# A change to a kernel

A Trainium2 kernel in raw Bass. Each change is traced through the code before it is run; then its result is given, and at the end why.

## The inputs

From the reference program:

~~~python
D_MODEL = 1024
BATCH = 1
SEQ = 256
DEPTH = 2
N_A_LAYERS = DEPTH // 2
N_B_LAYERS = DEPTH - N_A_LAYERS
N_DENSE = (DEPTH + 1) // 2
N_MOE = DEPTH // 2
RMS_EPS = 1e-6
A_HEADS = 4
A_INNER = D_MODEL
A_HEAD_DIM = A_INNER // A_HEADS
A_CONV = 4
A_CHUNK = 64
B_HEADS = 16
B_HEAD_DIM = D_MODEL // B_HEADS
B_KV_GROUPS = 4
B_REP = B_HEADS // B_KV_GROUPS
CMP_LEN = 32
CMP_STRIDE = 16
CMP_HIDDEN = 256
SEL_BLOCK = 64
SEL_TOPN = 16
WINDOW = 512
NSA_Q_BLOCK = 32
FORCED_SCORE = 1e4
FFN_DENSE = 2816
N_EXPERTS = 8
TOP_K = 2
FFN_EXPERT = 3584
FFN_TOKEN_BLOCK = 128
kernel_name = "yoco_mlstm_nsa_moe_block"
_drawn_inputs = setup_inputs
def setup_inputs(seed: int = 0) -> dict:
    key = jax.random.key(seed)
    ks = jax.random.split(key, 24)
    f32 = jnp.float32
    def nrm(k, shape, s):
        return jax.random.normal(k, shape, f32) * s
    D = D_MODEL
    HD = B_HEADS * B_HEAD_DIM
    GD = B_KV_GROUPS * B_HEAD_DIM
    i_bias = nrm(ks[4], (N_A_LAYERS, A_HEADS), 0.1)
    f_bias = jnp.linspace(3.0, 6.0, A_HEADS, dtype=f32)[None, :] + nrm(ks[5], (N_A_LAYERS, A_HEADS), 0.1)
    return {
        "x": nrm(ks[0], (BATCH, SEQ, D), 1.0),
        "norm_mix": 1.0 + nrm(ks[1], (DEPTH, D), 0.02),
        "norm_ffn": 1.0 + nrm(ks[2], (DEPTH, D), 0.02),
        "a_w_in": nrm(ks[3], (N_A_LAYERS, D, 4 * A_INNER + 2 * A_HEADS), D ** -0.5),
        "a_b_gate": jnp.concatenate([i_bias, f_bias], axis=-1),
        "a_conv": nrm(ks[6], (N_A_LAYERS, A_CONV, 2 * A_INNER), A_CONV ** -0.5),
        "a_norm_h": 1.0 + nrm(ks[7], (N_A_LAYERS, A_INNER), 0.02),
        "a_w_out": nrm(ks[8], (N_A_LAYERS, A_INNER, D), A_INNER ** -0.5),
        "norm_kv": 1.0 + nrm(ks[9], (D,), 0.02),
        "b_w_kv": nrm(ks[10], (D, 6 * GD), D ** -0.5),
        "b_cmp_pos": nrm(ks[11], (CMP_LEN, 2, B_HEAD_DIM), 0.02),
        "b_cmp_w1": nrm(ks[12], (2, CMP_LEN * B_HEAD_DIM, CMP_HIDDEN), (CMP_LEN * B_HEAD_DIM) ** -0.5),
        "b_cmp_w2": nrm(ks[13], (2, CMP_HIDDEN, B_HEAD_DIM), CMP_HIDDEN ** -0.5),
        "b_w_q": nrm(ks[14], (N_B_LAYERS, D, HD + 3 * B_HEADS), D ** -0.5),
        "b_b_gate": nrm(ks[15], (N_B_LAYERS, 3 * B_HEADS), 0.02),
        "b_w_out": nrm(ks[16], (N_B_LAYERS, HD, D), HD ** -0.5),
        "f_w_gu": nrm(ks[17], (N_DENSE, D, 2 * FFN_DENSE), D ** -0.5),
        "f_w_down": nrm(ks[18], (N_DENSE, FFN_DENSE, D), FFN_DENSE ** -0.5),
        "m_router": nrm(ks[19], (N_MOE, D, N_EXPERTS), D ** -0.5),
        "m_w_gu": nrm(ks[20], (N_MOE, N_EXPERTS, D, 2 * FFN_EXPERT), D ** -0.5),
        "m_w_down": nrm(ks[21], (N_MOE, N_EXPERTS, FFN_EXPERT, D), FFN_EXPERT ** -0.5),
        "norm_final": 1.0 + nrm(ks[22], (D,), 0.02),
    }
def setup_inputs(seed=0):
    import zlib
    import numpy as np
    out = dict(_drawn_inputs(seed))
    spreads = {}
    factors = {'norm_kv': 2.724, 'b_cmp_pos': 3.321, 'b_b_gate': 5.025, 'norm_final': 2.824}
    for name, (base, spread) in spreads.items():
        noise = np.random.default_rng([zlib.crc32(name.encode()), seed]).standard_normal(out[name].shape)
        drawn = base * np.exp(spread * noise) if base else spread * noise
        out[name] = __import__('jax').numpy.asarray(drawn.astype(out[name].dtype))
    for name, factor in factors.items():
        out[name] = (out[name] * factor).astype(out[name].dtype)
    return out
~~~

## The kernel

This version passes the check below. Parts that the changes do not touch are left out, as marked.

~~~python
import concourse.bass as bass
from concourse import mybir
from contextlib import ExitStack
P = 128
D, T = 1024, 256
NT, KD = T // P, D // P
HA, DA = 4, 256
HB, DB, G, R = 16, 64, 4, 4
NC_, CL, CS = 15, 32, 16
CH = 256
FD, NE, FE = 2816, 8, 3584
EPS = 1e-6
# ... lines 13 to 35 left out
C_END = C_WS + KD * WS
def trunk(nc, x, packed, wts, moe, norm_ffn1, norm_final, out):
# ... lines 38 to 51 left out
    w_hi, _ = sb("w_hi", [P, SPLIT, SLOT], FR)
    w_lo, _ = sb("w_lo", [P, RAW, SLOT], FR, raw_at)
    xs, _ = sb("xs", [P, NT, D])
    xn, xn_at = sb("xn", [P, NT, D])
    ht_hi, ht_at = sb("ht_hi", [P, KD, T], FR)
    ht_lo, _ = sb("ht_lo", [P, KD, T], FR)
    at_hi, a0 = sb("at_hi", [P, 22 * T], FR)
    at_lo, _ = sb("at_lo", [P, 22 * T], FR)
    arena_end = edge[0]
    sg, sg_at = sb("sg", [P, NT, 512])
    av, _ = sb("av", [P, NT, 512])
    pk, pk_at = sb("pk", [P, C_END])
    ws_hi, _ = sb("ws_hi", [P, KD, WS + NE], FR)
    ws_lo, _ = sb("ws_lo", [P, KD, WS], FR)
    ident, _ = sb("ident", [P, P])
    tri_mask, tri_at = sb("tri_mask", [P, T])
    small, small_at = sb("small", [P, 512])
    sel_oh, _ = sb("sel_oh", [P, NT, P], FR)
    slot_iota, _ = sb("slot_iota", [P, P])
    rows, _ = sb("rows", [4, 8, T], F32, sg_at)
    o = a0
    qk, _ = sb("qk", [P, 16, T], F32, o); o += 16 * T * 4
    va, _ = sb("va", [P, NT, HA, DA + 1], F32, o); o += NT * HA * (DA + 1) * 4
    og, _ = sb("og", [P, NT, D], F32, o); o += NT * D * 4
    wd, _ = sb("wd", [P, HA, 384], F32, o); o += HA * 384 * 4
    pd, _ = sb("pd", [P, 2, 384], F32, o); o += 2 * 384 * 4
    nsel, _ = sb("nsel", [4, HA, P], F32, o); o += HA * P * 4
    assert o <= arena_end
    o = a0
    kt, _ = sb("kt", [P, 2, G, T], F32, o); o += 2 * G * T * 4
    vv, _ = sb("vv", [P, NT, 2, G * DB], F32, o); o += NT * 2 * G * DB * 4
    qt, _ = sb("qt", [P, 8, T], F32, o); o += 8 * T * 4
    ct_at = o
    ct, _ = sb("ct", [P, 2, G, T], F32, o); o += 2 * G * T * 4
    xf_at = o
    xf, _ = sb("xf", [P, XW], F32, o); o += (XW * 4 + 31) // 32 * 32
    hidt, _ = sb("hidt", [P, 2, 2, G * NC_], F32, o); o += 4 * G * NC_ * 4
    vbd, _ = sb("vbd", [P, G, R * DB], F32, o); o += G * R * DB * 4
    dat, _ = sb("dat", [P, NT, T], F32, o); o += NT * T * 4
    att, _ = sb("att", [P, 2, 2, 32], F32, o); o += 128 * 4
    gat, _ = sb("gat", [P, NT, 48], F32, o); o += 96 * 4
    coef, _ = sb("coef", [P, 2, 32], F32, o); o += 64 * 4
    assert o <= arena_end, (o, arena_end)
    xc_hi, _ = sb("xc_hi", [P, XW], FR, ct_at)
    xc_lo, _ = sb("xc_lo", [P, XW], FR, sg_at)
    hid, _ = sb("hid", [G * NC_, 2, CH], F32, small_at)
    sc, _ = sb("sc", [P, SC, 512], F32, xf_at)
    ptg = [sb("pt_even", [P, 4, R, P], F32, sg_at)[0], sb("pt_odd", [P, 4, R, P], F32, ct_at)[0]]
    pc, _ = sb("pc", [P, HB, 32], F32, small_at)
    hg_hi, _ = sb("hg_hi", [P, NT, D], FR, a0 + 28 * P * 4)
    hg_lo, _ = sb("hg_lo", [P, NT, D], FR, a0 + 22 * T * 4 + 28 * P * 4)
    junk, _ = sb("junk", [P, NT, D], F32, a0)
    pct, _ = sb("pct", [P, NT, 512], F32, xn_at)
    rows_g, _ = sb("rows_g", [P, D], F32, xn_at)
    y_hi, _ = sb("y_hi", [P, D], FR, xn_at)
    y_lo, _ = sb("y_lo", [P, D], FR, xn_at + D * 4)
    g1b, _ = sb("g1b", [P, D], F32, sg_at)
    gfb, _ = sb("gfb", [P, D], F32, ht_at)
    dcb, dcb_at = sb("dcb", [P, NT, HB, NC_])
    cval, _ = sb("cval", [P, NT, NC_])
    ones, _ = sb("ones", [P, P])
    tri1, _ = sb("tri1", [P, P])
    tri8, _ = sb("tri8", [P, NE, NE])
    at_b, hk_at = sb("at_b", [P, 28 * P], FR)
    selt, _ = sb("selt", [P, 2, 2 * P], FR)
    gcol, _ = sb("gcol", [P, 2])
    hk_hi, _ = sb("hk_hi", [P, KD, T], FR, hk_at)
    hk_lo, _ = sb("hk_lo", [P, KD, T], FR, hk_at + KD * T * 4)
    assert KD * T * 8 <= (28 + 4) * P * 4
    iot, _ = sb("iot", [P, NE])
    tab, _ = sb("tab", [1, 32], I32)
    posj, _ = sb("posj", [P, NT, COLS])
    gatej, _ = sb("gatej", [P, NT, COLS])
    consts, _ = sb("consts", [P, 4])
    stats, _ = sb("stats", [P, 64])
    cmx, _ = sb("cmx", [P, 2, HB])
    kc, _ = sb("kc", [P, G, 48])
    big8, _ = sb("big8", [P, 2, NT * NE * NE], F32, dcb_at)
    lgt, _ = sb("lgt", [P, NT, P], F32, dcb_at)
    rt, _ = sb("rt", [P, 16, NT * NE])
    picks, _ = sb("picks", [P, 12, NE], F32, dcb_at)
    pwork, _ = sb("pwork", [P, NT, 8, NE], F32, dcb_at + 12 * NE * 4)
    sgt, _ = sb("sgt", [P, 2, 4 * CAP_B], F32, pk_at)
    avt, _ = sb("avt", [P, 2, 4 * CAP_B], F32, pk_at + 8 * CAP_B * 4)
    fold, _ = sb("fold", [P, CAP_B], F32, tri_at)
    assert edge[0] <= nc.sbuf_usable_end, edge[0]
    B = [ctx.enter_context(nc.psum_tensor(f"bank{i}", [P, 512], F32)) for i in range(8)]
# ... lines 139 to 149 left out
    s_sq, s_rstd, s_xn = sem("squares_summed"), sem("rstd_ready"), sem("xn_ready")
    s_xt, s_hth, s_htl = sem("transposed"), sem("ht_hi_ready"), sem("ht_lo_ready")
# ... lines 152 to 166 left out
    s_w2, s_kc = sem("compressed"), sem("compressed_copied")
# ... lines 168 to 187 left out
    FF0, DN0, KV0, W10, VV0, BO0, N0 = 20, 42, 53, 59, 65, 67, 71
# ... lines 189 to 218 left out
    def _(sp):
# ... lines 220 to 257 left out
        for n in range(4):
# ... lines 259 to 261 left out
            sp.dma_start(out[0, t * P:(t + 1) * P, w], xn[:, t, w]).then_inc(s_out, 16)
        sp.wait_ge(s_out, 16 * 4)
    @block.gpsimd
    def _(pool):
# ... lines 266 to 271 left out
        step(g.memset(ident[:], 0.0))
        step(g.affine_select(out=ident[:], in_=ident[:], compare_op=ALU.not_equal, fill=1.0, base=0,
# ... lines 274 to 348 left out
    def _(act):
        a = nc.scalar.activation
        done = [0]
        def split_to(m):
            while done[0] <= min(m, N0 - 1 + TURN):
                n = done[0]
                act.wait_ge(landed[n % RAW], 16 * (n // RAW + 1))
                if n >= SPLIT:
                    act.wait_ge(s_used, n - SPLIT + 1)
                a(w_hi[:, n % SPLIT, :], raw[:, n % RAW, :], ACT.Copy).then_inc(s_hi, 1)
                done[0] += 1
# ... lines 360 to 367 left out
        def square(i, t, updates=None, dst=xn):
# ... lines 369 to 373 left out
        def squares(i, updates=None, dst=xn):
            for t in range(NT):
                square(i, t, updates, dst)
        def tile_high(t, gain, base, banks, pairs=range(4)):
            for b in pairs:
                act.wait_ge(s_xt, base + 4 * t + b + 1)
# ... lines 380 to 383 left out
        def ht_high(p, gain, base, dst=ht_hi, banks=(0, 1, 2, 3)):
            for b in range(4):
                act.wait_ge(s_xt, base + b + 1)
# ... lines 387 to 392 left out
        split_to(0)
        act.wait_ge(s_pk, 16)
        ht_high(0, 0, 0)
        a(ws_hi[:, :, 0:WS], pk[:, C_WS:C_END].rearrange("p (k n) -> p k n", k=KD), ACT.Copy).then_inc(s_wshi, 1)
# ... lines 397 to 406 left out
        for s in range(8):
            split_to(s + AHEAD)
# ... lines 409 to 417 left out
        split_to(V0 + AHEAD)
# ... lines 419 to 423 left out
        for c in range(2):
            split_to(V0 + 2 * c + 1 + AHEAD)
# ... lines 426 to 433 left out
        def head_out(h):
            act.wait_ge(s_den, h + 1)
            for t in range(NT):
                a(xn[:, t, h * DA:(h + 1) * DA], num_banks(h)[t][:, 0:DA], ACT.Copy,
                  scale=stats[:, 52 + t:53 + t]).then_inc(s_hs, 1)
            for t in range(NT):
                act.wait_ge(s_hs, 2 * h + t + 1)
                col = 36 + 4 * (h // 2) + 2 * (h % 2) + t
                a(wd[:, h, 0:DA], xn[:, t, h * DA:(h + 1) * DA], ACT.Square,
                  accum_out=stats[:, col:col + 1]).then_inc(s_hq, 1)
                act.wait_ge(s_hq, 2 * h + t + 1)
        for h in range(HA):
            if h == 3:
                head_out(3)
            split_to(O0 + h + AHEAD)
# ... lines 449 to 452 left out
        split_to(WO0 + AHEAD - 1)
# ... lines 454 to 456 left out
        split_to(FF0 + 1)
# ... lines 458 to 460 left out
        split_to(FF0 + 2)
        tile_high(1, 2, 12, (4, 5, 6, 7), (2, 3))
        square(1, 1, 0)
        def act_high(bank, dst, n):
            act.wait_ge(s_tp, n)
            a(dst, bank, ACT.Copy).then_inc(s_tph, 1)
        def dense_high(c):
            for b in range(2 if c < 5 else 1):
                act_high(B[4 + b][:, :], at_hi[:, (4 * c + 2 * b) * T:(4 * c + 2 * b + 2) * T], 2 * c + b + 1)
        for c in range(6):
            n = FF0 + 4 * c
            width = 512 if c < 5 else 256
            split_to(n + (1 if c < 5 else 0) + AHEAD)
# ... lines 474 to 481 left out
            split_to(n + (3 if c < 5 else 1) + AHEAD)
        dense_high(5)
        split_to(KV0 - 1 + AHEAD)
# ... lines 485 to 487 left out
        for i in range(4):
            split_to(KV0 + i + AHEAD)
            act.wait_ge(s_used, KV0 + i + 1)
            bank = B[4 + i % 2]
            lower = bank[0:64, :].rearrange("p (b t) -> p b t", b=2)
# ... lines 493 to 502 left out
        def q_copied(i):
            split_to(Q_SLOT[i] + AHEAD)
# ... lines 505 to 509 left out
        for c in range(2):
            split_to(W10 + 2 * c + 1 + AHEAD)
# ... lines 512 to 522 left out
        for odd in range(2):
            rows_ = slice(64 * odd, 64 * odd + 64)
            a(kc[rows_, :, 32 * odd:32 * odd + NC_], B[5][rows_, 0:G * NC_].rearrange("p (g n) -> p g n", g=G),
              ACT.Copy).then_inc(s_kc, 1)
        for r in range(R):
            a(vbd[32 * r:32 * r + NC_, :, r * DB:(r + 1) * DB],
              B[6][0:NC_, 0:G * DB].rearrange("p (g d) -> p g d", g=G), ACT.Copy).then_inc(s_kc, 1)
        split_to(BO0 + 1)
# ... lines 531 to 561 left out
        for n in range(2 * HB):
# ... lines 563 to 577 left out
            if n in (24, 26):
                split_half(BO0 + 2, n == 26)
        head_t(2 * HB - 1)
        group_high(2 * G - 2)
        split_to(BO0 + 3)
        group_high(2 * G - 1)
        act.dma_start(g1b[:], norm_ffn1.partition_broadcast(P).rearrange("p a d -> p (a d)")).then_inc(s_g1b, 16)
        split_to(N0 + 1)
        def gained_high(t):
            act.wait_ge(s_hgx, t + 1)
            a(hg_hi[:, t, :], xn[:, t, :], ACT.Copy).then_inc(s_hgh, 1)
# ... lines 589 to 593 left out
        a(xn[:, 1, 0:512], xs[:, 1, 0:512], ACT.Square, accum_out=stats[:, 20:21]).then_inc(s_sqh, 1)
        act.wait_ge(s_xu, 12)
        a(xn[:, 1, 512:D], xs[:, 1, 512:D], ACT.Square, accum_out=stats[:, 13:14]).then_inc(s_sq, 1)
# ... lines 597 to 602 left out
        split_to(N0 + 2)
        gained_high(1)
        split_to(N0 - 1 + TURN)
        def gathered_rows(h, bank, n):
            act.wait_ge(s_ga, n + h + 1)
            a(rows_g[:, h * 512:(h + 1) * 512], bank[:, :], ACT.Copy).then_inc(s_gr, 1)
        def gathered_high(h, bank, n, kind):
            first, width = (0, P) if kind == 0 else (4, CAP_B)
            act.wait_ge(s_gt, n + h + 1)
            a(ht_hi[:, first + 2 * h:first + 2 * h + 2, :].rearrange("p k (o t) -> p (k o) t", o=2)[:, :, 0:width],
              bank[:, :].rearrange("p (k t) -> p k t", k=4)[:, :, 0:width], ACT.Copy).then_inc(s_gah, 1)
# ... lines 614 to 622 left out
        def phase(i, first, up, up_plus, down, gather, gather_job):
# ... lines 624 to 635 left out
            def high_a(c, plus):
                act.wait_ge(s_tp, (i + plus) * 7 + (11 + c + 1))
                a(at_hi[:, 4 * c * P:(4 * c + 4) * P], B[4 + c % 2][:, :], ACT.Copy).then_inc(s_tph, 1)
# ... lines 639 to 730 left out
    def _(dve):
        v = nc.vector
        done, ch = [0], [0]
        def split_to(m):
            while done[0] <= min(m, N0 - 1 + TURN):
                n = done[0]
                dve.wait_ge(s_hi, n + 1)
                v.tensor_tensor(w_lo[:, n % RAW, :], raw[:, n % RAW, :], w_hi[:, n % SPLIT, :].bitcast(F32),
                                ALU.subtract).then_inc(s_lo, 1)
                done[0] += 1
# ... lines 741 to 751 left out
        def normed_tile(i, t):
            dve.wait_ge(s_rstd, NT * i + t + 1)
            v.tensor_scalar(xn[:, t, :], xs[:, t, :], stats[:, 4 * i + 2 + t:4 * i + 3 + t], None,
                            ALU.mult).then_inc(s_xn, 1)
# ... lines 756 to 793 left out
        small_weights = pk[:, C_WS:C_END].rearrange("p (k n) -> p k n", k=KD)
# ... lines 795 to 810 left out
        for s in range(8):
            split_to(s + AHEAD)
# ... lines 813 to 831 left out
        split_to(V0 + AHEAD - 1)
# ... lines 833 to 837 left out
        split_to(O0 + AHEAD - 1)
# ... lines 839 to 856 left out
        for h in range(HA):
            if h + 1 < HA:
                weighted(h + 1)
            if h < 3:
                split_to(O0 + h + AHEAD)
            inv_den(h)
        for b in range(2):
            dve.wait_ge(s_hr, b + 1)
            for t in range(NT):
                dve.wait_ge(s_oc, 2 * b + t + 1)
                for h in (2 * b, 2 * b + 1):
                    xv = xn[:, t, h * DA:(h + 1) * DA]
# ... lines 869 to 871 left out
                    if h == 3:
                        dve.wait_ge(s_dc, ch[0])
                        ins.then_inc(s_xn, 1)
# ... lines 875 to 879 left out
        split_to(FF0 + 1)
        residual(0, (4, 5, 6, 7), FF0 - 1, range(2))
        tile_low(2, 0, 2, (0, 1, 2, 3))
        residual(0, (4, 5, 6, 7), FF0 - 1, (2,))
        tile_low(2, 1, 2, (4, 5, 6, 7), (0, 1))
        residual(0, (4, 5, 6, 7), FF0 - 1, (3,))
        split_to(FF0 + 2)
        tile_low(2, 1, 2, (4, 5, 6, 7), (2, 3))
        def dense_low(c):
            for b in range(2 if c < 5 else 1):
                dve.wait_ge(s_tph, 2 * c + b + 1)
                dst = slice((4 * c + 2 * b) * T, (4 * c + 2 * b + 2) * T)
                v.tensor_tensor(at_lo[:, dst], B[4 + b][:, :], at_hi[:, dst].bitcast(F32), ALU.subtract).then_inc(s_tpl, 1)
        for c in range(6):
            n = FF0 + 4 * c
            width = 512 if c < 5 else 256
            split_to(n + (1 if c < 5 else 0) + AHEAD)
            if c:
                dense_low(c - 1)
            split_to(n + (3 if c < 5 else 1) + AHEAD)
            for t in range(NT):
                tile_ready(dve, s_u, c, t, n + (3 if c < 5 else 1))
                dve.wait_ge(s_silu, 2 * c + t + 1)
                if c:
                    dve.wait_ge(s_tp, 2 * c)
                v.scalar_tensor_tensor(av[:, t, 0:width], B[2 + t][:, 0:width], stats[:, 6 + t:7 + t], sg[:, t, 0:width],
                                       ALU.mult, ALU.mult).then_inc(s_mul, 1)
        dense_low(5)
        split_to(KV0 - 2 + AHEAD)
        residual(1, (0, 1, 2, 3), KV0 - 1)
        normed(2)
        ht_low(3, 3, hk_hi, hk_lo)
        ht_low(4, 4)
        def token_blocks():
            for c in range(2):
                dve.wait_ge(s_kva, 2 * c + 2)
                dve.wait_ge(s_kvd, 2 * c + 2)
                dst = xf[:, 960 * c:960 * c + 960].rearrange("p (j n) -> p j n", j=16)
                for g in range(G):
                    src = ct[:, c, g, :]
                    blocks = bass.AP(src.tensor, src.offset, [list(src.ap[0]), [2, 16], [CS, NC_]])
                    pos = pk[:, C_POS + 16 * c:C_POS + 16 * c + 16].rearrange("p (j o) -> p j o", o=1).broadcast_to([P, 16, NC_])
                    ins = v.tensor_tensor(dst[:, :, g * NC_:(g + 1) * NC_], blocks, pos, ALU.add)
                    if g == G - 1:
                        dve.wait_ge(s_dc, ch[0])
                        ins.then_inc(s_xf, 1)
                    else:
                        ins.then_inc(s_dc, 1)
                        ch[0] += 1
        for i in range(4):
            split_to(KV0 + i + AHEAD)
            dve.wait_ge(s_used, KV0 + i + 1)
            upper = B[4 + i % 2][64:128, :].rearrange("p (b t) -> p b t", b=2)
            if i < 2:
                v.tensor_copy(ct[0:64, i, 1::2, :], upper).then_inc(s_kvd, 1)
                v.tensor_copy(ct[64:128, i, 1::2, 0:T - 1], upper[:, :, 1:T]).then_inc(s_kvd, 1)
            else:
                v.tensor_copy(kt[0:64, i - 2, 1::2, :], upper).then_inc(s_kvd, 1)
                v.tensor_copy(kt[64:128, i - 2, 1::2, :], upper).then_inc(s_kvd, 1)
            if i == 1:
                token_blocks()
        dve.wait_ge(s_xch, 1)
        v.tensor_tensor(xc_lo[:], xf[:], xc_hi[:].bitcast(F32), ALU.subtract).then_inc(s_xf, 1)
        split_to(Q_SLOT[2] + AHEAD)
        dve.wait_ge(s_ng, 1)
        for n, col in enumerate((8, 36)):
            v.tensor_tensor(gat[:, :, 24 * n:24 * n + 24],
                            B[2][:, T:T + 2 * WS].rearrange("p (t n) -> p t n", t=2)[:, :, col:col + 24],
                            pk[:, C_BG + 24 * n:C_BG + 24 * n + 24].rearrange("p (o n) -> p o n", o=1)
                            .broadcast_to([P, 2, 24]), ALU.add).then_inc(s_ngb, 1)
        dve.wait_ge(s_nge, 1)
# ... lines 951 to 957 stand in the diff
                dve.wait_ge(s_ct, t)
            p = pc[:, :, 0:NC_]
            step(v.tensor_tensor(p, B[7][:, :].rearrange("p (h n) -> p h n", n=32)[:, :, 0:NC_], dcb[:, cmp_tile(t), :, :], ALU.add))
            step(v.tensor_reduce(cmx[:, 0, :], p, AX.X, ALU.max))
            v.tensor_tensor(p, p, cmx[:, 0, :].rearrange("p (h o) -> p h o", o=1).broadcast_to([P, HB, NC_]),
                            ALU.subtract).then_inc(s_cb, 1)
        def cmp_sums(t):
            dve.wait_ge(s_ce, t + 1)
            p = pc[:, :, 0:NC_]
            step(v.tensor_tensor(p, p, cval[:, cmp_tile(t), :].rearrange("p (o n) -> p o n", o=1).broadcast_to([P, HB, NC_]),
                                 ALU.mult))
            step(v.tensor_reduce(cmx[:, 1, :], p, AX.X, ALU.add))
        def cmp_probs(t):
            p = pc[:, :, 0:NC_]
            step(v.tensor_scalar(cmx[:, 1, :], cmx[:, 1, :], 1e-30, None, ALU.max))
            step(v.reciprocal(cmx[:, 1, :], cmx[:, 1, :]))
            gv = gat[:, cmp_tile(t), :].rearrange("p (h b) -> p h b", b=3)
            step(v.tensor_tensor(cmx[:, 1, :], cmx[:, 1, :], gv[:, :, 0], ALU.mult))
            v.tensor_tensor(p, p, cmx[:, 1, :].rearrange("p (h o) -> p h o", o=1).broadcast_to([P, HB, NC_]),
                            ALU.mult).then_inc(s_cp, 1)
        def head_bias(n):
            t, h = head(n)
            lk = P * (t + 1)
            dve.wait_ge(s_as, n + 1)
            if n >= SC:
                dve.wait_ge(s_at, n - SC + 1)
            dst = sc[:, n % SC, 0:2 * lk].rearrange("p (b k) -> p b k", b=2)
            step(v.scalar_tensor_tensor(
                dst, dat[:, t, 0:lk].rearrange("p (o k) -> p o k", o=1).broadcast_to([P, 2, lk]),
                float(2.0 ** (-8.0 * (h + 1) / HB)), B[n % 3][:, 0:2 * lk].rearrange("p (b k) -> p b k", b=2),
                ALU.mult, ALU.add))
            v.tensor_reduce(att[:, 0, :, n:n + 1], dst, AX.X, ALU.max, negate=True).then_inc(s_ab, 1)
        def head_scale(n):
            t, h = head(n)
            lk = P * (t + 1)
            dve.wait_ge(s_ae, 2 * n + 2)
            step(v.reciprocal(coef[:, :, n:n + 1], att[:, 1, :, n:n + 1]))
            v.tensor_tensor(coef[:, :, n:n + 1], coef[:, :, n:n + 1],
                            gat[:, t, 3 * h + 1:3 * h + 3].rearrange("p (b o) -> p b o", o=1), ALU.mult).then_inc(s_cf, 1)
            dve.wait_ge(s_cf, n + 1)
            last = sc[:, n % SC, lk:2 * lk]
            v.tensor_scalar(last, last, coef[:, 1, n:n + 1], None, ALU.mult).then_inc(s_scd, 1)
        def group_low(grp):
            t, g = ORDER[grp]
            dve.wait_ge(s_aoh, 2 * grp + 2)
            for odd in range(2):
                dst = (slice(64 * odd, 64 * odd + 64), slice(2 * g, 2 * g + 2), slice(t * P, (t + 1) * P))
                v.tensor_tensor(ht_lo[dst], B[4 + grp % 2][0:64, :].rearrange("p (k o q) -> p o k q", k=2, o=2)[:, odd, :, :],
                                ht_hi[dst].bitcast(F32), ALU.subtract).then_inc(s_aol, 1)
# ... lines 1007 to 1012 stand in the diff
                head_bias(n + 2)
            if n in (1, 7):
                cmp_bias(n // 7)
            if n in (2, 9):
                cmp_sums(n // 9)
            if n in (2, 10):
                cmp_probs(n // 10)
            if n > 2 * R and n % R == 2:
                group_low(n // R - 2)
            if n in (25, 27):
                split_half(BO0 + 2, n == 27)
        group_low(2 * G - 2)
        split_to(BO0 + 3)
        group_low(2 * G - 1)
        split_to(N0 + 1)
        def gained_low(t):
            dve.wait_ge(s_hgh, t + 1)
            v.tensor_tensor(hg_lo[:, t, :], xn[:, t, :], hg_hi[:, t, :].bitcast(F32), ALU.subtract).then_inc(s_hgl, 1)
        def gained(t):
            dve.wait_ge(s_rstd, NT * 3 + t + 1)
            dve.wait_ge(s_g1b, 16)
            v.scalar_tensor_tensor(xn[:, t, :], xs[:, t, :], stats[:, 14 + t:15 + t], g1b[:], ALU.mult, ALU.mult).then_inc(s_hgx, 1)
        residual(2, (0, 1, 2, 7), N0 - 1, range(2))
        tile_low(5, 0, 6, (0, 3, 6, 1))
        residual(2, (0, 1, 2, 7), N0 - 1, (2,))
        gained(0)
        tile_low(5, 1, 6, (4, 5, 2, 7), (0, 1))
        residual(2, (0, 1, 2, 7), N0 - 1, (3,))
        gained_low(0)
        tile_low(5, 1, 6, (4, 5, 2, 7), (2, 3))
        def one_hot(j, cap=P):
            for t in range(NT):
                iota = slot_iota[:, 0:cap].rearrange("p (o n) -> p o n", o=1).broadcast_to([P, P // cap, cap])
                pos = posj[:, t, j].rearrange("p (o n) -> p o n", o=1).broadcast_to([P, P // cap, cap])
                v.tensor_tensor(sel_oh[:, t, :].rearrange("p (o n) -> p o n", n=cap), iota, pos,
                                ALU.is_equal).then_inc(s_sel, 1)
        r = [rt[:, k, :].rearrange("p (t e) -> p t e", t=NT) for k in range(16)]
        rf = [rt[:, k, :] for k in range(16)]
        L = r[0]
        dve.wait_ge(s_lg, 1)
        step(v.tensor_reduce(L, B[6][:, 0:2 * NT * NE].rearrange("p (t s e) -> p t e s", t=NT, s=2), AX.X, ALU.add))
        dve.wait_ge(s_rstd, NT * 3 + 2)
        step(v.tensor_tensor(L, L, stats[:, 14:16].rearrange("p (t o) -> p t o", o=1).broadcast_to([P, NT, NE]), ALU.mult))
        wins = big8[:, 0, :].rearrange("p (t e f) -> p t e f", t=NT, e=NE)
        ties = big8[:, 1, :].rearrange("p (t e f) -> p t e f", t=NT, e=NE)
        for t in range(NT):
            mine = L[:, t, :].rearrange("p (e o) -> p e o", o=1).broadcast_to([P, NE, NE])
            other = L[:, t, :].rearrange("p (o e) -> p o e", o=1).broadcast_to([P, NE, NE])
            v.tensor_tensor(wins[:, t, :, :], other, mine, ALU.is_gt).then_inc(s_dc, 1)
            v.tensor_tensor(ties[:, t, :, :], other, mine, ALU.is_equal).then_inc(s_dc, 1)
            ch[0] += 2
        step(v.tensor_reduce(r[4][:, :, 0], L, AX.X, ALU.max))
        v.tensor_tensor(r[1], L, r[4][:, :, 0:1].broadcast_to([P, NT, NE]), ALU.subtract).then_inc(s_le, 1)
        step(v.tensor_tensor(ties, ties, tri8[:].rearrange("p (o e) f -> p o e f", o=1).broadcast_to([P, NT, NE, NE]), ALU.mult))
        step(v.tensor_tensor(wins, wins, ties, ALU.add))
        step(v.tensor_reduce(r[3], wins, AX.X, ALU.add))
        v.tensor_scalar(rf[5], rf[3], 2.0, None, ALU.is_lt).then_inc(s_selm, 1)
        gained(1)
        dve.wait_ge(s_rank, 1)
        cnt = r[7][:, 0, :]
        step(v.tensor_copy(rt[:, 6:8, :].rearrange("p a b -> p (a b)"), B[1][:, 0:2 * NT * NE]))
        step(v.tensor_tensor(r[6][:, 1, :], r[6][:, 1, :], cnt, ALU.add))
        dve.wait_ge(s_selm, 1)
        step(v.scalar_tensor_tensor(rf[6], rf[6], 1.0, rf[5], ALU.add, ALU.mult))
        step(v.tensor_scalar(posj[:, :, 0:1], r[6][:, :, 0:1], -1.0, None, ALU.add))
        one_hot(slice(0, 1))
        gained_low(1)
        dve.wait_ge(s_lex, 1)
        step(v.tensor_tensor(rf[2], rf[2], rf[5], ALU.mult))
        step(v.tensor_reduce(r[4][:, :, 1], r[2], AX.X, ALU.add))
        step(v.reciprocal(r[4][:, :, 2], r[4][:, :, 1]))
# ... lines 1084 to 1160 left out
        def gathered_low(h, bank, n, kind):
            dve.wait_ge(s_gah, n + h + 1)
            if kind == 0:
                v.tensor_tensor(ht_lo[:, 2 * h:2 * h + 2, :].rearrange("p k t -> p (k t)"), bank[:, :],
                                ht_hi[:, 2 * h:2 * h + 2, :].rearrange("p k t -> p (k t)").bitcast(F32),
                                ALU.subtract).then_inc(s_gal, 1)
            else:
                both = ht_hi[:, 4 + 2 * h:6 + 2 * h, :].rearrange("p k (o t) -> p (k o) t", o=2)
                v.tensor_tensor(both[:, :, CAP_B:P], bank[:, :].rearrange("p (k t) -> p k t", k=4)[:, :, CAP_B:P],
# ... lines 1170 to 1174 left out
        split_to(N0 - 1 + TURN)
        def phase(i, first, up, up_plus, down, gather, gather_job):
# ... lines 1177 to 1186 left out
            def low_a(c, plus):
                dve.wait_ge(s_tph, (i + plus) * 7 + (11 + c + 1))
                dst = slice(4 * c * P, (4 * c + 4) * P)
                v.tensor_tensor(at_lo[:, dst], B[4 + c % 2][:, :], at_hi[:, dst].bitcast(F32), ALU.subtract).then_inc(s_tpl, 1)
# ... lines 1191 to 1261 left out
            if down is not None:
# ... lines 1263 to 1270 left out
                for n, bank in enumerate(scatter_banks(gather is None)):
# ... lines 1272 to 1275 left out
                    v.tensor_tensor(xv, xv, B[bank][:, :], ALU.add).then_inc(s_xu, 1)
# ... lines 1277 to 1293 left out
        for t in range(NT):
            inv = stats[:, 18 + t:19 + t]
            dve.wait_ge(s_rstd, 4 * NT + t + 1)
            for half in range(2):
                w = slice(half * 512, half * 512 + 512)
                v.scalar_tensor_tensor(xn[:, t, w], xs[:, t, w], inv, gfb[:, w], ALU.mult, ALU.mult).then_inc(s_fin, 1)
    @block.tensor
    def _(pe):
        mm = nc.tensor.matmul
        def mm3(out_, sh, sl, mh, ml, first, last):
            mm(out_, sh, mh, start=first, stop=False)
            mm(out_, sh, ml, start=False, stop=False)
            return mm(out_, sl, mh, start=False, stop=last)
        def wait_slot(n, i=None):
            pe.wait_ge(s_lo, (n if i is None else i * JOB_SLOTS + n) + 1)
        def transposed(p, xn_count, banks=(0, 1, 2, 3)):
            for t in range(NT):
                pe.wait_ge(s_xn, xn_count - NT + t + 1)
                for k in range(KD):
                    ins = nc.tensor.transpose(B[banks[k // 2]][:, (k % 2) * 256 + t * P:(k % 2) * 256 + (t + 1) * P],
                                              xn[:, t, k * P:(k + 1) * P], ident[:])
                    if t == NT - 1 and k % 2:
                        ins.then_inc(s_xt, 1)
        def turned_tile(t, xn_count, banks):
            pe.wait_ge(s_xn, xn_count)
            for k in range(KD):
                ins = nc.tensor.transpose(B[banks[k // 2]][:, (k % 2) * P:(k % 2 + 1) * P], xn[:, t, k * P:(k + 1) * P], ident[:])
                if k % 2:
                    ins.then_inc(s_xt, 1)
        def turned_x(t, stage, halves, banks):
            for h in halves:
                pe.wait_ge(s_xu, 4 * stage + 2 * t + h + 1)
                for k in range(4 * h, 4 * h + 4):
                    ins = nc.tensor.transpose(B[banks[k // 2]][:, (k % 2) * P:(k % 2 + 1) * P], xs[:, t, k * P:(k + 1) * P],
                                              ident[:])
                    if k % 2:
                        ins.then_inc(s_xt, 1)
# ... lines 1331 to 1339 left out
        def features(n, bank, fresh=None, hi=ht_hi, lo=ht_lo):
            wait_slot(n)
            for b in range(2):
                for k in range(KD):
                    if b == 0:
                        fresh_k(fresh, k)
                    ins = mm3(bank[:, b * 256:b * 256 + 256], weights(w_hi, n, 256)[:, k, b * P:(b + 1) * P],
                              weights(w_lo, n, 256)[:, k, b * P:(b + 1) * P], hi[:, k, :], lo[:, k, :],
                              k == 0, k == KD - 1)
# ... lines 1349 to 1393 left out
        def small_features(bank, fresh=None):
            for k in range(KD):
                fresh_k(fresh, k)
                ins = mm3(bank[0:WS, 0:T], ws_hi[:, k, 0:WS], ws_lo[:, k, :], ht_hi[:, k, :], ht_lo[:, k, :],
                          k == 0, k == KD - 1)
            return ins
        def small_tokens(bank, src):
            for t in range(NT):
                ins = nc.tensor.transpose(bank[:, T + t * WS:T + (t + 1) * WS], src[:, t * P:(t + 1) * P],
                                          ident[0:WS, 0:WS])
# ... lines 1404 to 1407 left out
        for k in range(KD):
            fresh_k(0, k)
            if k == KD // 2:
                wait_slot(QK0)
            for b in range(2):
                ins = mm3(B[6 + b][:, 0:T], weights(w_hi, QK0, 256)[:, k, b * P:(b + 1) * P],
                          weights(w_lo, QK0, 256)[:, k, b * P:(b + 1) * P], ht_hi[:, k, :], ht_lo[:, k, :], k == 0, k == KD - 1)
# ... lines 1415 to 1417 left out
        for s in range(1, 8):
# ... lines 1419 to 1421 left out
            if s == 4:
                pe.wait_ge(s_rows, 2)
                for row, c0 in ((4, 0), (7, 8)):
                    for t in range(NT):
                        ins = nc.tensor.transpose(B[5][:, c0 + 4 * t:c0 + 4 * t + 4],
                                                  rows[:, row, t * P:(t + 1) * P], ident[0:4, 0:4])
                ins.then_inc(s_cols, 1)
                for h in range(HA):
                    ins = mm(B[6 + h // 2][:, (h % 2) * T:(h % 2) * T + T], nsel[:, h, :], rows[:, 5, :],
# ... lines 1431 to 1436 left out
        def scores(h):
# ... lines 1438 to 1442 left out
            bank = B[4 + h % 2]
            for d in range(2):
                mm(bank[:, 0:T], qk[:, 8 + 2 * h + d, 0:P], qk[:, 2 * h + d, :], start=d == 0, stop=d == 1)
            for d in range(2):
                ins = mm(bank[:, T:384], qk[:, 8 + 2 * h + d, P:T], qk[:, 2 * h + d, P:T], start=d == 0, stop=d == 1)
            ins.then_inc(s_s, 1)
        def numerator(h):
# ... lines 1450 to 1457 left out
            mm(n0[:, 0:DA + 1], p[:, 0:P], va[:, 0, h, :], start=True, stop=True)
            mm(n1[:, 0:DA + 1], p[:, P:T], va[:, 0, h, :], start=True, stop=False)
            mm(n1[:, 0:DA + 1], p[:, T:384], va[:, 1, h, :], start=False, stop=True).then_inc(s_num, 1)
        scores(0)
        scores(1)
        pe.wait_ge(s_vc, 2)
        for h in range(HA):
            if h == 2:
                pe.wait_ge(s_vc, 4)
            c, half = divmod(h, 2)
            if h < 3:
                wide(O0 + h, 512, (2 - 2 * c, 3 - 2 * c), 4 * half, 4, half == 0, half == 1, s_o)
            numerator(h)
            if h + 2 < HA:
                scores(h + 2)
        wide(O0 + 3, 512, (0, 1), 4, 4, False, True, s_o)
        pe.wait_ge(s_oc, 3)
        turned_tile(0, 3, (2, 3, 6, 7))
        down_two(WO0, (4, 5, 6, 7), 0, True, False, {(0, 0, 1): lambda: turned_tile(1, 4, (0, 1, 2, 3))}, 1)
        down_two(WO0 + 2, (4, 5, 6, 7), 4, False, True,
                 {(1, 0, 0): lambda: turned_x(0, 0, (0, 1), (0, 1, 2, 3)), (1, 1, 0): lambda: turned_x(1, 0, (0,), (4, 5))}, 1)
        def first_gates():
            for t in range(NT):
                for half in range(2):
                    wait_slot(FF0 + half)
                    for k in range(4):
                        kt = 4 * half + k
                        fresh_tile(2, t, kt)
                        ins = mm3(B[t][:, :], hth(kt, t), htl(kt, t), weights(w_hi, FF0 + half, 512)[:, k, :],
                                  weights(w_lo, FF0 + half, 512)[:, k, :], kt == 0, kt == 7)
                    if t == 1:
                        ins.then_inc(s_used, 1)
                    elif half == 1:
                        ins.then_inc(s_g, 1)
                    else:
                        turned_x(1, 0, (1,), (4, 5, 6, 7))
        def dense_t(c):
            pe.wait_ge(s_mul, 2 * c + 2)
            for b in range(2 if c < 5 else 1):
                if c:
                    pe.wait_ge(s_tpl, 2 * (c - 1) + b + 1)
                for j in range(2):
                    for t in range(NT):
                        blk = 2 * b + j
                        ins = nc.tensor.transpose(B[4 + b][:, j * 256 + t * P:j * 256 + (t + 1) * P],
                                                  av[:, t, blk * P:(blk + 1) * P], ident[:])
                ins.then_inc(s_tp, 1)
        for c in range(6):
            n = FF0 + 4 * c
            if c:
                pe.wait_ge(s_silu, 2 * c)
            if c == 0:
                first_gates()
            elif c < 5:
                for half in range(2):
                    wide(n + half, 512, (0, 1), 4 * half, 4, half == 0, half == 1, s_g)
            else:
                wide(n, 256, (0, 1), 0, 8, True, True, s_g)
            if c:
                dense_t(c - 1)
                pe.wait_ge(s_mul, 2 * c)
            if c < 5:
                for half in range(2):
                    wide(n + 2 + half, 512, (2, 3), 4 * half, 4, half == 0, half == 1, s_u)
            else:
                wide(n + 1, 256, (2, 3), 0, 8, True, True, s_u)
        dense_t(5)
        def ath(k, t):
            return at_hi[:, k * T + t * P:k * T + (t + 1) * P]
        def atl(k, t):
            return at_lo[:, k * T + t * P:k * T + (t + 1) * P]
        pe.wait_ge(s_silu, 12)
# ... lines 1530 to 1536 stand in the diff
                pe.wait_ge(s_kvd, 2 * (i - 1))
            features(KV0 + i, B[4 + i % 2], None if i else 3, hk_hi, hk_lo)
        pe.wait_ge(s_htl, 40)
        for i in range(2):
            features(Q_SLOT[i], B[i])
        for c in range(2):
            if c == 0:
                pe.wait_ge(s_xf, 3)
            for half in range(2):
                n = W10 + 2 * c + half
                wait_slot(n)
                for j in range(8):
                    jj = 8 * half + j
                    at = 960 * c + 60 * jj
                    ins = mm3(B[6 + c][0:XM, 0:CH], xc_hi[:, at:at + XM], xc_lo[:, at:at + XM],
                              weights(w_hi, n, CH)[:, j, :], weights(w_lo, n, CH)[:, j, :], jj == 0, jj == 15)
                ins.then_inc(s_used, 1)
        small_features(B[2]).then_inc(s_sf, 1)
        pe.wait_ge(s_qc, 1)
        features(Q_SLOT[2], B[0])
        pe.wait_ge(s_sfc, 1)
        small_tokens(B[2], sc[0:WS, 2, 0:T]).then_inc(s_ng, 1)
        pe.wait_ge(s_hid, 2)
        pe.wait_ge(s_kva, 8)
        pe.wait_ge(s_kvd, 8)
        for c in range(2):
            for hb in range(2):
                ins = nc.tensor.transpose(B[4][:, (2 * c + hb) * 60:(2 * c + hb) * 60 + 60],
                                          hid[:, c, hb * P:(hb + 1) * P], ident[0:G * NC_, 0:G * NC_])
        ins.then_inc(s_hidt, 1)
        pe.wait_ge(s_qc, 2)
        features(Q_SLOT[3], B[1])
        pe.wait_ge(s_hidc, 1)
        w2 = pk[:, C_W2:C_W2 + 256].rearrange("p (c h d) -> p c h d", c=2, h=2)
        for top in (0, 64):
            for hb in range(2):
                mm(B[5][top:top + 64, 0:G * NC_], w2[:, 0, hb, :], hidt[:, 0, hb, :], start=hb == 0, stop=hb == 1)
        for g in range(G):
            for hb in range(2):
# ... lines 1576 to 1582 stand in the diff
            for k in range(KD):
                ins = mm3(B[4 + i][:, t * 256:(t + 1) * 256], hk_hi[:, k, t * P:(t + 1) * P], hk_lo[:, k, t * P:(t + 1) * P],
                          weights(w_hi, n, 256)[:, k, :], weights(w_lo, n, 256)[:, k, :], k == 0, k == KD - 1)
            if t == NT - 1:
                ins.then_inc(s_used, 1)
        def cmp_scores(t, pairs):
            for pair in pairs:
                ins = mm(B[7][:, pair * 64:pair * 64 + 48], qt[:, pair, cmp_tile(t) * P:(cmp_tile(t) + 1) * P],
                         kc[:, 2 * pair // R, :], start=True, stop=True)
            if pairs[-1] == HB // 2 - 1:
                ins.then_inc(s_cs, 1)
        def cmp_transpose(t):
            pe.wait_ge(s_cp, t + 1)
            for g in range(G):
                ins = nc.tensor.transpose(B[7][:, g * P:(g + 1) * P],
                                          pc[:, g * R:(g + 1) * R, :].rearrange("p h n -> p (h n)"), ident[:])
            ins.then_inc(s_ct, 1)
        def head_scores(n):
            t, h = head(n)
            lk = P * (t + 1)
            lo = 64 * (h % 2)
            if n >= 3:
                pe.wait_ge(s_ab, n - 2)
            mm(B[n % 3][:, 0:2 * lk], qt[lo:lo + 64, h // 2, t * P:(t + 1) * P], kt[lo:lo + 64, :, h // R, 0:lk],
               start=True, stop=True).then_inc(s_as, 1)
        def head_transpose(n):
            blocks = 2 * (head(n)[0] + 1)
            pe.wait_ge(s_sca, n + 1)
            pe.wait_ge(s_scd, n + 1)
            if n >= 2:
                pe.wait_ge(s_atc, n - 1)
            for b in range(blocks):
                ins = nc.tensor.transpose(B[(3, 6)[n % 2]][:, b * P:(b + 1) * P], sc[:, n % SC, b * P:(b + 1) * P], ident[:])
            ins.then_inc(s_at, 1)
        def group_part(grp, j):
            t, g = ORDER[grp]
            if j == 0:
                pe.wait_ge(s_atc, R * (grp + 1))
                pe.wait_ge(s_ctc, 1 if t == FIRST_T else 2)
                pe.wait_ge(s_kva, 12)
                if grp >= 2:
                    pe.wait_ge(s_aol, 2 * (grp - 1))
            bank = B[4 + grp % 2]
            if j < 2 * (t + 1):
                b, k = divmod(j, t + 1)
                mm(bank[0:64, :], vv[:, k, b, g * DB:(g + 1) * DB], ptg[grp % 2][:, j, :, :]
                   .rearrange("p r q -> p (r q)"), start=j == 0, stop=False)
            ins = mm(bank[0:64, j * P:(j + 1) * P], vbd[:, g, j * DB:(j + 1) * DB], pct[:, t, g * P:(g + 1) * P],
                     start=False, stop=j == R - 1)
            if j == R - 1:
                ins.then_inc(s_av, 1)
        pe.wait_ge(s_qc, 4)
# ... lines 1635 to 1640 stand in the diff
        for n in range(2 * HB):
            if n + 3 < 2 * HB:
                head_scores(n + 3)
            if n > R:
                group_part((n - 1) // R - 1, (n - 1) % R)
            if n == 5:
# ... lines 1647 to 1652 stand in the diff
            if n in (3, 11):
                cmp_transpose(n // 11)
        group_part(2 * G - 2, R - 1)
        def heads_ready(k):
            pe.wait_ge(s_aol, 2 * (1 + max(ORDER.index((t, k)) for t in range(NT))))
        for k in range(2):
            heads_ready(k)
            down(BO0 + k, (0, 1, 2, 7), 2 * k, k == 0, False)
            if k == 0:
                for j in range(R):
                    group_part(2 * G - 1, j)
        heads_ready(2)
        heads_ready(3)
        banks_x = (4, 5, 2, 7)
        down_two(BO0 + 2, (0, 1, 2, 7), 4, False, True,
                 {(1, 0, 0): lambda: turned_x(0, 2, (0, 1), (0, 3, 6, 1)), (1, 1, 0): lambda: turned_x(1, 2, (0,), banks_x)})
        def logits(t, ks):
            for k in ks:
                fresh_tile(5, t, k)
                to = B[3 * t][0:2 * NE, 0:P]
                mm(to, ws_hi[:, k, 64:64 + 2 * NE], hth(k, t), start=k == 0, stop=False)
                ins = mm(to, ws_hi[:, k, 64:64 + 2 * NE], htl(k, t), start=False, stop=k == KD - 1)
            if ks[-1] == KD - 1:
                ins.then_inc(s_lgt, 1)
        pe.wait_ge(s_wslo, 2)
        logits(0, range(0, 4))
        turned_x(1, 2, (1,), banks_x)
        logits(0, range(4, KD))
        logits(1, range(KD))
        for t in range(NT):
            pe.wait_ge(s_lgc, t + 1)
            ins = nc.tensor.transpose(B[6][:, 2 * NE * t:2 * NE * (t + 1)], lgt[0:2 * NE, t, :], ident[0:2 * NE, 0:2 * NE])
        ins.then_inc(s_lg, 1)
        pe.wait_ge(s_selm, 1)
        mm(B[1][:, 0:2 * NE], tri1[:], rt[:, 5, :], start=True, stop=True)
        mm(B[1][:, 2 * NE:4 * NE], ones[:], rt[:, 5, :], start=True, stop=True).then_inc(s_rank, 1)
        def gather(h, bank, job, first=False):
            pe.wait_ge(s_sel, job * 2 + 2)
            for t in range(NT):
                if first:
                    pe.wait_ge(s_hgh, t + 1)
                for part in (hg_hi, hg_lo):
                    if first and part is hg_lo:
                        pe.wait_ge(s_hgl, t + 1)
                    ins = mm(bank[:, :], sel_oh[:, t, :], part[:, t, h * 512:(h + 1) * 512],
                             start=t == 0 and part is hg_hi, stop=t == 1 and part is hg_lo)
            ins.then_inc(s_ga, 1)
        def places(job):
            for t in range(NT):
                mm(B[6][:, 2 * P:2 * P + 1], sel_oh[:, t, :].bitcast(F32), gatej[:, t, column(job)], start=t == 0, stop=t == 1)
            for t in range(NT):
                ins = nc.tensor.transpose(B[6][:, t * P:(t + 1) * P], sel_oh[:, t, :].bitcast(F32), ident[:])
            ins.then_inc(s_gs, 1)
        def gather_t(h, bank, job):
            pe.wait_ge(s_gr, job * 2 + (h + 1))
            for k in range(4):
                ins = nc.tensor.transpose(bank[:, k * P:(k + 1) * P], rows_g[:, (4 * h + k) * P:(4 * h + k + 1) * P], ident[:])
            ins.then_inc(s_gt, 1)
        def gu(i, n, s, bank, kind):
            pe.wait_ge(s_lo, i * (2 * JOB_SLOTS) + (n + 1))
            half = s % 2
            for k in range(4):
                kk = 4 * half + k
                block = slice((kk % 2) * P, (kk % 2) * P + P)
                if kind == 0:
                    ins = mm3(bank[:, :], ht_hi[:, kk // 2, block], ht_lo[:, kk // 2, block], weights(w_hi, n, 512)[:, k, :],
                              weights(w_lo, n, 512)[:, k, :], kk == 0, kk == 7)
                else:
                    both = ht_hi[:, 4 + kk // 2, block]
                    mm(bank[:, :], both, weights(w_hi, n, 512)[:, k, :], start=kk == 0, stop=False)
                    ins = mm(bank[:, :], both, weights(w_lo, n, 512)[:, k, :], start=False, stop=kk == 7)
            ins.then_inc(s_used, 1)
        def down_part(i, n, d, kind, to=2):
# ... lines 1726 to 1730 left out
            for half in range(2):
                for k in range(2):
# ... lines 1733 to 1735 left out
                    if kind == 0:
                        ins = mm3(B[to + half][:, :], at_hi[:, block], at_lo[:, block], weights(w_hi, n, 1024)[:, k, w],
                                  weights(w_lo, n, 1024)[:, k, w], first, last)
                    else:
                        mm(B[to + half][:, :], at_b[:, block], weights(w_hi, n, 1024)[:, k, w], start=first, stop=False)
                        ins = mm(B[to + half][:, :], at_b[:, block], weights(w_lo, n, 1024)[:, k, w], start=False, stop=last)
# ... lines 1742 to 1744 left out
        def last_down(i, n):
            pe.wait_ge(landed[n % RAW], i * (16 * 2 * JOB_SLOTS // RAW) + 16 * (n // RAW + 1))
            pe.wait_ge(s_bact, i * 7 + 7)
            for half in range(2):
                mm(B[half][0:CAP_B, :], avt[:, 0, 3 * CAP_B:4 * CAP_B], raw[:, n % RAW, 1024 + half * 512:1536 + half * 512],
# ... lines 1750 to 1753 left out
            for half in range(2):
                w = slice(half * 512, half * 512 + 512)
                mm(B[half][:, :], at_b[:, block], weights(w_hi, n, 1024)[:, 0, w], start=False, stop=False)
                ins = mm(B[half][:, :], at_b[:, block], weights(w_lo, n, 1024)[:, 0, w], start=False, stop=True)
# ... lines 1758 to 1771 left out
        def phase(i, first, up, up_plus, down, gather_at, gather_job, following):
            paired = up is not None and down is not None
            length = (UP_SLOTS if up is not None else 0) + (DOWN_SLOTS if down is not None else 0)
            def turned(c, plus):
# ... lines 1776 to 1780 left out
                for j in range(4):
                    ins = nc.tensor.transpose(B[4 + c % 2][:, j * P:(j + 1) * P], av[:, 0, j * P:(j + 1) * P], ident[:])
                ins.then_inc(s_tp, 1)
            def folded(c):
# ... lines 1785 to 1790 left out
                for half, src in enumerate((sg, av)):
                    for j in range(4):
                        to = (4 * half + j) * CAP_B
                        ins = mm(B[4 + c % 2][:, to:to + CAP_B], src[:, c % 2, j * P:(j + 1) * P], fold[:],
# ... lines 1795 to 1860 left out
            for n, b in enumerate(scatter_banks(gather_at is None)):
# ... lines 1862 to 1864 left out
                mm(B[b][:, :], sel, y_hi[:, half * 512:(half + 1) * 512], start=True, stop=False)
                mm(B[b][:, :], sel, y_lo[:, half * 512:(half + 1) * 512], start=False, stop=True).then_inc(s_scat, 1)
# ... lines 1867 to 1879 left out
def kernel(**inputs):
# ... lines 1881 to 1884 left out
    def columns(v):
        return v.reshape(KD, P).T
# ... lines 1887 to 1901 left out
    packed[:, C_WS:C_END] = ws.reshape(KD, P, WS).transpose(1, 0, 2).reshape(P, KD * WS)
# ... lines 1903 to 1943 left out
~~~

## The check

Each version is built for the chip and then run in the instruction-level simulator with its race detector on. The run must end, and the outputs must be finite and agree with the reference within bounds. A version can fail by a data race, a semaphore race, a deadlock, NaN or inf, wrong values, a read of memory that it has not written, or a refusal by the build. The simulator fills memory that was never written with NaN and refuses most reads of bytes that still belong to an earlier tile.

## Change 1, to the kernel above

~~~diff
--- before.py
+++ after.py
@@ -951,7 +951,6 @@
         g96 = gat[:].rearrange("p t n -> p (t n)")
         step(v.tensor_scalar(g96, g96, 1.0, None, ALU.add))
         step(v.reciprocal(g96, g96))
-        split_to(BO0 + 1)
         def cmp_bias(t):
             dve.wait_ge(s_cs, t + 1)
             if t:
@@ -1007,6 +1006,7 @@
         dve.wait_ge(s_const, 4)
         head_bias(0)
         head_bias(1)
+        split_to(BO0 + 1)
         for n in range(2 * HB):
             head_scale(n)
             if n + 2 < 2 * HB:
@@ -1530,7 +1530,18 @@
         for k in range(11):
             pe.wait_ge(s_tpl, min(k + 1, 11))
             down(DN0 + k, (0, 1, 2, 3), 2 * k, k == 0, k == 10, ath, atl)
-        transposed(3, 6)
+        def held(bank, left, right, count):
+            for _ in range(count):
+                mm(bank[:, :], left, right, start=True, stop=True)
+        for t in range(NT):
+            held(B[6], at_hi[:, 0:P], at_hi[:, 0:512], 5)
+            pe.wait_ge(s_xn, 6 + t + 1)
+            for k in range(KD):
+                ins = nc.tensor.transpose(B[k // 2][:, (k % 2) * 256 + t * P:(k % 2) * 256 + (t + 1) * P],
+                                          xn[:, t, k * P:(k + 1) * P], ident[:])
+                if t == NT - 1 and k % 2:
+                    ins.then_inc(s_xt, 1)
+        held(B[6], at_hi[:, 0:P], at_hi[:, 0:512], 4)
         for i in range(4):
             if i >= 2:
                 pe.wait_ge(s_kva, 2 * (i - 1))
@@ -1576,7 +1587,6 @@
                 ins = mm(B[6][0:NC_, g * DB:(g + 1) * DB], hidt[:, 1, hb, g * NC_:(g + 1) * NC_], w2[:, 1, hb, :],
                          start=hb == 0, stop=hb == 1)
         ins.then_inc(s_w2, 1)
-        pe.wait_ge(s_kc, 6)
         def values(i, t):
             n = VV0 + i
             wait_slot(n)
@@ -1635,6 +1645,7 @@
         pe.wait_ge(s_ngb, 2)
         for n in range(3):
             head_scores(n)
+        pe.wait_ge(s_kc, 2)
         cmp_scores(0, range(HB // 2))
         for t in range(NT):
             values(0, t)
@@ -1647,6 +1658,8 @@
                 pe.wait_ge(s_ctc, 1)
             if n in (5, 6):
                 cmp_scores(1, range(4 * (n - 5), 4 * (n - 5) + 4))
+            if n == 1:
+                pe.wait_ge(s_kc, 6)
             head_transpose(n)
             if n < 2:
                 values(1, n)
~~~

### Trace

1. The diff, hunk by hunk.
 - DVE: `split_to(BO0 + 1)` (BO0+1 = 68) leaves its place before `cmp_bias`.
 - DVE: the same call returns after `head_bias(0)` and `head_bias(1)`. It touches `w_lo`, `raw`, `w_hi`, `s_hi` and `s_lo`.
 - PE: `transposed(3, 6)` becomes an inline loop over t. It has `held` matmuls into B[6] from `at_hi`, waits on `s_xn`, transposes into B[0..3] and increments of `s_xt`. Four more held matmuls follow.
 - PE: `pe.wait_ge(s_kc, 6)` is removed before `values`.
 - PE: `pe.wait_ge(s_kc, 2)` is added before `cmp_scores(0, ...)`.
 - PE: `pe.wait_ge(s_kc, 6)` is added at n == 1 before `head_transpose(1)`.

2. The moved DVE split. Could `head_bias(0)` or `head_bias(1)` wait on something that needs slots up to 68?
 `head_bias` waits on `s_as` at 1 and 2, which `head_scores(0..2)` raises.
 PE issues those before `values(0, t)`, the first printed user of slot VV0 = 65, in this stretch.
 In turn the split waits on `s_hi`, raised by ACT at its own unchanged `split_to(BO0 + 1)`, before the head loop.
 PE then meets `wait_slot(65)` only after issuing the `head_scores` whose `s_as` counts both biases wait for. No cycle appears in this order.

3. The `held` operands. `at_hi[:, 0:P]` is a 128-column stationary operand and `at_hi[:, 0:512]` a 512-column moving operand, both FR.
 The output is B[6][:, :], 512 fp32, one 2 KiB bank, with `start=True, stop=True`. This fits the one-bank matmul rule in the Trainium skill's page "PSUM — Partial Sum Buffer".
 Who wrote these bytes? `dense_high(0)` writes `at_hi[:, 0:512]` from B[4] and `at_hi[:, 512:1024]` from B[5]. `down(DN0)` already reads the first blocks, so they are written and ordered.

4. Does another engine still read B[6] when `held` begins?
 `turned_x(1, 0, (1,), (4, 5, 6, 7))` filled it earlier; ACT's `tile_high(1, 2, 12, (4, 5, 6, 7), (2, 3))` and DVE's `tile_low` of the same pairs read it.
 PE consumes the resulting `ht` through `fresh_tile(2, t, kt)` in `first_gates`. DVE's low part follows ACT's high part.
 The later dense transposes use only B[4] and B[5]. The next PE writer of B[6] is W10 with c = 0, on the same queue.

5. Could the arena at `a0` be overwritten under `held`?
 `kt` starts at `a0`, and DVE writes it for i = 2, 3 after `dve.wait_ge(s_used, KV0 + i + 1)`.
 Those increments come from `features(KV0 + i, ...)`, behind every held matmul in PE order. TensorE matmuls complete in program order, as the Trainium skill's page "TensorE: Matmul & The Clock Gate" states.
 `junk` also starts at `a0`. Whether ACT's squares for norm 2 go there stands in left-out lines 485 to 487, so nothing is concluded from it.

6. The replaced transpose waits. The helper has `pe.wait_ge(s_xn, xn_count - NT + t + 1)`.
 With `xn_count = 6` and NT = 2 it waits for 5 at t = 0 and 6 at t = 1.
 The new line is `pe.wait_ge(s_xn, 6 + t + 1)`, which gives 7 at t = 0 and 8 at t = 1. Does `s_xn` reach 7 by then?

7. Count of `s_xn`. `normed_tile` adds one per tile.
 In the layer A output loop, the `h == 3` branch executes `ins.then_inc(s_xn, 1)` only for b = 1, at t = 0 and t = 1, which is two increments.
 PE consumes them with `turned_tile(0, 3, ...)` and `turned_tile(1, 4, ...)`. Thus the first norm contributed two, and the value after layer A is 4.
 Norm 1 uses `turned_x`, which waits on `s_xu` and transposes `xs`; it takes no `s_xn`.
 Then comes `normed(2)`, for two tiles: 5 and 6. The old waits of 5 and 6 match these exactly. The value stands at 6 when PE asks for 7.

8. Can anything later on DVE or another engine supply a seventh increment?
 After `normed(2)` DVE runs `ht_low(3, 3, hk_hi, hk_lo)`, which subtracts the high part of the same transposed tiles. Its body is left out, but the high part comes from ACT's `ht_high`.
 That helper opens with `act.wait_ge(s_xt, base + b + 1)`.
 The `s_xt` increments for this norm are in the new PE loop, at `t == NT - 1 and k % 2`, behind both waits.
 So PE waits for `s_xn` = 7, ACT waits for `s_xt` and DVE waits for ACT. The later printed DVE work, `token_blocks` and the head loop, also needs PE's `features` first. The printed Pool lines show no `s_xn` increment, and the exact old counts leave no room for an extra one before this point.

9. Does PE reach this loop? `down(DN0 + k, ...)` up to k = 10 runs with unchanged waits, and the five held matmuls for t = 0 need nothing new.
 PE then stops at t = 0, on the wait for 7. This depends on no timing.

10. The `s_kc` hunks. ACT raises two counts after reading B[5] into `kc`, then four after reading B[6] into `vbd`.
 `cmp_scores(0)` needs `kc`: the wait for 2 closes it. `values(0, t)` writes B[4]. `values(1, n)` writes B[5], whose readers are covered by 2.
 `head_transpose(0)` writes B[3]; `head_transpose(1)` writes B[6] and follows the wait for 6.
 The first `group_part` is at n = 5, after that wait, so `vbd` is covered too. These moves hold on the printed lines.

11. Ranking. The moved split and the reduced `s_kc` waits close on their semaphores. The possible `junk` overlap rests on unseen lines. The certain fault is `pe.wait_ge(s_xn, 7)` with six increments available and no seventh that can arrive. The forecast is a deadlock in the norm-2 transposes, on every schedule.

Verdict before the run: it deadlocks (chance of passing: 3 in 100).

### Result

The version deadlocked.

~~~text
DeadlockException: Deadlock detected!
simulate(): machine quiescent with 63 timeline(s) still parked — deadlock:
  core 0 I-10318: parked on SemWait { wait: SyncWait { sync_type: semaphore, id: 127, ant_name: Some("xn_ready"), wait_mode: sem_ge_imm, wait_value: Some(7), wait_reg: None }, receive_overhead_ns: 29 }
  core 0 I-10336
~~~

## Trying a fix

Steps 6 to 8 found this fault: the message's `xn_ready` parked at wait_value 7 is `pe.wait_ge(s_xn, 6 + t + 1)` at t = 0, with six increments available. The text is cut after I-10336. The repair supplies the helper's thresholds, 5 and 6.

~~~diff
--- before.py
+++ after.py
@@ -1536,5 +1536,5 @@
         for t in range(NT):
             held(B[6], at_hi[:, 0:P], at_hi[:, 0:512], 5)
-            pe.wait_ge(s_xn, 6 + t + 1)
+            pe.wait_ge(s_xn, 6 - NT + t + 1)
             for k in range(KD):
                 ins = nc.tensor.transpose(B[k // 2][:, (k % 2) * 256 + t * P:(k % 2) * 256 + (t + 1) * P],
~~~

With NT = 2 the waits become 5 and 6, the two increments of `normed(2)`, so each tile is transposed after its own write and nothing waits behind PE. The risk is a fault hidden so far: if the left-out squares of norm 2 write `junk`, they would race with `held` reading `at_hi[:, 0:512]`. The default `dst=xn` makes that unlikely. The moved split and the `s_kc` waits appear ordered. Chance of passing: 84 in 100.

The patched version passed the check.

The pass confirms that waits of 5 and 6 clear the deadlock; the patched version was not run on a chip. The patch cures the fault and adds no order: both waits are again those of `transposed(3, 6)`. It gives up no part of the change. The moved split, the `held` matmuls and the `s_kc` waits passed only together, so none is proven alone. The forecast's `junk` risk was a guess at left-out lines, and no race was reported.

## Why change 1 failed

The deciding rule comes from the code: a wait must not ask for more increments than can arrive while its own engine stands at it. Before the change, the `- NT` in the helper's `xn_count - NT + t + 1` protected these lines: it turned the total after `normed(2)` into one threshold per tile, so each transpose waited for its own normed tile. A chip would hang too (not run); the Trainium skill's page "Debugging Trainium Hangs" lists unsatisfiable semaphore waits as a cause.

The trace in hindsight. The forecast of a deadlock was right. Steps 6 and 7 decided it by recounting the increments against the new waits, and step 8 followed the chain of waits through `s_xt`. The patched version keeps the `held` matmuls, the moved `split_to(BO0 + 1)` and the split `s_kc` waits, so the closures of steps 2, 3, 4 and 10 agree with a simulator pass. The `junk` doubt of step 5 raised no report there either. Steps 5, 7 and 8 rested partly on left-out lines: the squares for norm 2, the first norm's use of `s_xn`, the body of `ht_low` and unprinted Pool work.

To carry over. When a helper such as `transposed` is inlined with its count argument, recompute each wait from the helper's own formula, here `xn_count - NT + t + 1`, and compare it with the increments that can arrive without the waiting engine going past that wait.
